# A change to a kernel

A Trainium2 kernel in Tile. Each change is traced through the code before it is run; then its result is given, and at the end why.

## The inputs

From the reference program:

~~~python
D_MODEL = 1024
BATCH = 1
SEQ = 1024
DEPTH = 1
HEAD_DIM = 64
RWKV_HEADS = 8
RWKV_WIDTH = RWKV_HEADS * HEAD_DIM
ATT_HEADS = 8
ATT_WIDTH = ATT_HEADS * HEAD_DIM
IDX_HEADS = 8
IDX_DIM = 64
DECAY_RANK = 64
AAA_RANK = 64
GATE_RANK = 128
MAX_TOPK = 256
Q_BLOCK = 128
ROPE_THETA = 10000.0
D_FF = ((8 * D_MODEL // 3 + 255) // 256) * 256
NORM_EPS = 1e-6
LNX_EPS = 64e-5
RWKV_COLS = 3 * RWKV_WIDTH + DECAY_RANK + AAA_RANK + GATE_RANK
ATT_COLS = 3 * ATT_WIDTH
IDX_COLS = IDX_HEADS * IDX_DIM + IDX_DIM + IDX_HEADS
GATE_COLS = 2 * D_MODEL
IN_COLS = RWKV_COLS + ATT_COLS + IDX_COLS + GATE_COLS
kernel_name = "hybrid_rwkv7_dsa_gated_block"
_drawn_inputs = setup_inputs
def setup_inputs(seed: int = 0) -> dict:
    key = jax.random.key(seed)
    ks = jax.random.split(key, 24)
    nrm = lambda k, shape, s: jax.random.normal(k, shape, jnp.float32) * s
    return {
        "x": jax.random.normal(ks[0], (BATCH, SEQ, D_MODEL), jnp.float32),
        "norm1_g": 1.0 + nrm(ks[1], (D_MODEL,), 0.05),
        "w_in": nrm(ks[2], (D_MODEL, IN_COLS), D_MODEL ** -0.5),
        "tshift_mu": jax.random.uniform(ks[3], (RWKV_COLS,), jnp.float32),
        "w_decay_up": nrm(ks[4], (DECAY_RANK, RWKV_WIDTH), 0.5 * DECAY_RANK ** -0.5),
        "w0": nrm(ks[5], (RWKV_WIDTH,), 0.5),
        "a_up": nrm(ks[6], (AAA_RANK, RWKV_WIDTH), 0.5 * AAA_RANK ** -0.5),
        "a0": nrm(ks[7], (RWKV_WIDTH,), 0.5),
        "g_up": nrm(ks[8], (GATE_RANK, RWKV_WIDTH), GATE_RANK ** -0.5),
        "k_k": 0.85 + nrm(ks[9], (RWKV_WIDTH,), 0.05),
        "k_a": 1.0 + nrm(ks[10], (RWKV_WIDTH,), 0.05),
        "r_k": nrm(ks[11], (RWKV_HEADS, HEAD_DIM), 0.1),
        "lnx_g": 1.0 + nrm(ks[12], (RWKV_WIDTH,), 0.05),
        "lnx_b": nrm(ks[13], (RWKV_WIDTH,), 0.01),
        "w_o_rwkv": nrm(ks[14], (RWKV_WIDTH, D_MODEL), RWKV_WIDTH ** -0.5),
        "w_o_att": nrm(ks[15], (ATT_WIDTH, D_MODEL), ATT_WIDTH ** -0.5),
        "w_out": nrm(ks[16], (D_MODEL, D_MODEL), D_MODEL ** -0.5),
        "norm2_g": 1.0 + nrm(ks[17], (D_MODEL,), 0.05),
        "w_ffn_in": nrm(ks[18], (D_MODEL, 2 * D_FF), D_MODEL ** -0.5),
        "w_ffn_out": nrm(ks[19], (D_FF, D_MODEL), D_FF ** -0.5),
        "normf_g": 1.0 + nrm(ks[20], (D_MODEL,), 0.05),
    }
def setup_inputs(seed=0):
    import zlib
    import numpy as np
    out = dict(_drawn_inputs(seed))
    spreads = {}
    factors = {'w_decay_up': 2.862, 'k_k': 50.771, 'k_a': 2.728, 'lnx_g': 3.531, 'lnx_b': 25.071}
    for name, (base, spread) in spreads.items():
        noise = np.random.default_rng([zlib.crc32(name.encode()), seed]).standard_normal(out[name].shape)
        drawn = base * np.exp(spread * noise) if base else spread * noise
        out[name] = __import__('jax').numpy.asarray(drawn.astype(out[name].dtype))
    for name, factor in factors.items():
        out[name] = (out[name] * factor).astype(out[name].dtype)
    return out
~~~

## The kernel

This version passes the check below. Parts that the changes do not touch are left out, as marked.

~~~python
import math
from collections import deque
from contextlib import ExitStack
import numpy as np
import concourse.bass as bass
import concourse.tile as tile
from concourse import mybir
from concourse._compat import with_exitstack
F32 = mybir.dt.float32
F32R = mybir.dt.float32r
BF16 = mybir.dt.bfloat16
U32 = mybir.dt.uint32
AF = mybir.ActivationFunctionType
ALU = mybir.AluOpType
AX = mybir.AxisListType
D = 1024
S = 1024
HT = 512
NFF = 22
GROUPS = [(0, 8), (8, 8), (16, 6)]
TOPK = 256
C1 = math.exp(-0.5)
NEG = -3.0e38
BIG = 1.0e30
CT_R, CT_K, CT_V, CT_WA, CT_GD = 0, 4, 8, 12, 13
CT_Q, CT_AK, CT_AV = 14, 18, 22
CT_IQ, CT_IK = 26, 30
CT_GA, CT_GB = 31, 39
NCT = 47
P_N1, P_N2, P_NF, P_MU, P_W0, P_A0, P_KK, P_KA, P_LG, P_LB, P_RK = 0, 8, 16, 24, 38, 42, 46, 50, 54, 58, 62
NPAR = 66
K_ID, K_ONE, K_CAUS, K_BO = range(4)
@with_exitstack
def block_kernel(ctx: ExitStack, tc: tile.TileContext, ins: dict, outT: bass.AP, stop=None, dbg=None):
    nc = tc.nc
    V, A, G, T, SY = nc.vector, nc.scalar, nc.gpsimd, nc.tensor, nc.sync
    cp = ctx.enter_context(tc.tile_pool(name="cp", bufs=1))
    wp = ctx.enter_context(tc.tile_pool(name="wp", bufs=2))
    tp = ctx.enter_context(tc.tile_pool(name="tp", bufs=4))
    dp = ctx.enter_context(tc.tile_pool(name="dp", bufs=1, space=bass.MemoryType.DRAM))
    psA = ctx.enter_context(tc.tile_pool(name="psA", bufs=3, space=bass.MemoryType.PSUM))
    psM = ctx.enter_context(tc.tile_pool(name="psM", bufs=5, space=bass.MemoryType.PSUM))
    kc = cp.tile([128, 2, 128], F32, name="kc")
    SY.dma_start(kc, ins["consts"][:, 0:2, :])
    ident, ones = kc[:, K_ID, :], kc[:, K_ONE, :]
    par = cp.tile([128, NPAR], F32, name="par")
    SY.dma_start(par, ins["params"])
    omu = cp.tile([128, 14], F32, name="omu")
    V.tensor_scalar(omu, par[:, P_MU:P_MU + 14], -1.0, 1.0, op0=ALU.mult, op1=ALU.add)
    hb = cp.tile([128, 16], F32, name="hb")
# ... lines 51 to 53 left out
    mhalf = cp.tile([128, 16], F32, name="mhalf")
    V.memset(mhalf, -0.5)
    widx = cp.tile([128, 8, 8], F32, name="widx")
    halo = cp.tile([128, 14], F32, name="halo")
    def scratch(name, shape):
        return [dp.tile(shape, F32, name=f"{name}{h}") for h in range(2)]
    d_rw = {ct: dp.tile([n, 128, S], F32, name=f"d_rw{ct}")
# ... lines 61 to 66 left out
    d_g = scratch("d_g", [16, 128, HT])
    d_h = scratch("d_h", [8, 128, HT])
    d_ya = scratch("d_ya", [4, 128, HT])
    d_yb = scratch("d_yb", [4, 128, HT])
    d_n = [dp.tile([64, 32, 32], F32, name=f"d_n{q}") for q in range(4)]
    d_w = [dp.tile([64, 32, 32], F32, name=f"d_w{q}") for q in range(4)]
    def acc():
        return psA.tile([128, HT], F32, tag="acc", name="acc")
    def mix():
        return psM.tile([128, HT], F32, tag="mix", name="mix")
    def tmp():
        return tp.tile([128, HT], F32, tag="tmp", name="tmp")
    def split(hi, lo, x):
        A.activation(hi, x, AF.Copy)
        V.tensor_tensor(lo, x, hi.bitcast(F32), op=ALU.subtract)
    def weights(src, nk=8):
        with tc.high_priority():
            st = wp.tile([128, nk, 128], F32, tag="wst", name="wst", bufs=3)
            SY.dma_start(st, src)
            hi = wp.tile([128, nk, 128], F32R, tag="whi", name="whi")
            lo = wp.tile([128, nk, 128], F32R, tag="wlo", name="wlo")
            split(hi, lo, st)
        return hi, lo
    def mm3(ps, w, act, nk=8, wk=0, ak=0, tok=None):
        whi, wlo = w
        ahi, alo = act
        tok = slice(0, HT) if tok is None else tok
        for k in range(nk):
            T.matmul(ps, whi[:, wk + k, :], ahi[:, ak + k, tok], start=k == 0, stop=False)
            T.matmul(ps, whi[:, wk + k, :], alo[:, ak + k, tok], start=False, stop=False)
            if k % 2:
                yield 4
        for k in range(nk):
            T.matmul(ps, wlo[:, wk + k, :], ahi[:, ak + k, tok], start=False, stop=k == nk - 1)
            if k % 4 == 3 or k == nk - 1:
                yield k % 4 + 1
    fill = deque()
    credit = [0]
    def pump(n):
        credit[0] += n
        while credit[0] > 0 and fill:
            try:
                credit[0] -= next(fill[0])
            except StopIteration:
                fill.popleft()
        if not fill:
            credit[0] = 0
    def run(*gens):
        for g in gens:
            for _ in g:
                pass
    def blend(a, b, n, m):
        a, b = iter(a), iter(b)
        while a is not None or b is not None:
            for _ in range(n):
                if a is not None:
                    y = next(a, None)
                    if y is None:
                        a = None
                    else:
                        yield y
            for _ in range(m):
                if b is not None:
                    y = next(b, None)
                    if y is None:
                        b = None
                    else:
                        yield y
    def act_tiles(pool, tag, tags=None):
        hi, lo = ((tags or (f"{tag}hi", f"{tag}lo"))[i] for i in range(2))
        return (pool.tile([128, 8, HT], F32R, tag=hi, name=f"{tag}hi"),
                pool.tile([128, 8, HT], F32R, tag=lo, name=f"{tag}lo"))
    def opened(side, name, **kw):
        stack = ExitStack()
        return stack, stack.enter_context(tc.tile_pool(name=name, bufs=1, side=side, reuse_waits="tile", **kw))
    class Sumsq:
        def __init__(self, h):
            self.h = h
            self.acc = tp.tile([128, HT], F32, tag="sacc", name="sacc", bufs=1)
        def add(self, k):
            if k == 0:
                A.activation(self.acc, self.h[:, 0, :], AF.Square)
            else:
                sq = tmp()
                A.activation(sq, self.h[:, k, :], AF.Square)
                V.tensor_tensor(self.acc, self.acc, sq, op=ALU.add)
        def apply(self, gcol, emit):
            h = self.h
            yield -10
            ss = mix()
            for t in range(4):
                T.matmul(ss[:, 2 * t:2 * t + 2], self.acc[:, t * 128:(t + 1) * 128], ones[:, 0:2],
                         start=True, stop=True)
            rs = tp.tile([128, 8], F32, tag="rs", name="rs", bufs=1)
            V.tensor_scalar(rs, ss[:, 0:8], 1.0 / D, 1e-6, op0=ALU.mult, op1=ALU.add)
            rs2 = tp.tile([128, 8], F32, tag="rs2", name="rs2", bufs=1)
            G.tensor_tensor(rs2, rs, mhalf[:, 0:8], op=ALU.pow)
            dg = tmp()
            for t in range(4):
                V.tensor_scalar(dg[:, t * 128:(t + 1) * 128], ident, rs2[:, 2 * t:2 * t + 1], None, op0=ALU.mult)
            yield -18
            rb = mix()
            for t in range(4):
                T.matmul(rb[:, t * 128:(t + 1) * 128], ones, dg[:, t * 128:(t + 1) * 128], start=True, stop=True)
            for k in range(8):
                u = tmp()
                V.scalar_tensor_tensor(u, h[:, k, :], par[:, gcol + k:gcol + k + 1], rb, op0=ALU.mult, op1=ALU.mult)
                emit(k, u)
            yield -16
        def split(self, gcol, tiles):
            hi, lo = tiles
            return self.apply(gcol, lambda k, u: split(hi[:, k, :], lo[:, k, :], u))
    def load_x(half, pool, tag):
        h = pool.tile([128, 8, HT], F32, tag=tag, name="h")
        src = ins["xT"][:, half * HT:(half + 1) * HT].rearrange("(k p) t -> p k t", p=128)
        for j in range(8):
            SY.dma_start(h[:, j, :], src[:, j, :])
        return h
    def norm1(half, pool, u):
        sq = Sumsq(load_x(half, pool, f"h{half}"))
        for k in range(8):
            sq.add(k)
        run(sq.split(P_N1, u))
    def proj(ct, us, out, off=0, between=None):
        w = weights(ins["w_in"][ct])
        for half, u in enumerate(us):
            if half == 1 and between:
                between()
            ps = acc()
            o = off if half == 0 else 0
            yield from mm3(ps[:, :HT - o], w, u, tok=slice(o, HT))
            out(half, ps)
    def stage(pool, dt=F32):
        return pool.tile([128, 2, HT], dt, tag="stg", name="stg", bufs=2)
    def proj_rwkv(us, pj):
        for g0, n in ((CT_WA, 1), (CT_GD, 1), (CT_K, 4), (CT_R, 4), (CT_V, 4)):
            for j in range(n):
                ct = g0 + j
                st = stage(pj)
                mu = par[:, P_MU + ct:P_MU + ct + 1]
                pss = []
                def out(half, ps):
                    s = st[:, half, :]
                    A.activation(s, ps, AF.Copy, scale=omu[:, ct:ct + 1])
                    V.scalar_tensor_tensor(s[:, 1:], ps[:, :HT - 1], mu, s[:, 1:], op0=ALU.mult, op1=ALU.add)
                    if half == 0:
                        A.activation(halo[:, ct:ct + 1], ps[:, HT - 1:HT], AF.Copy)
                    else:
                        V.scalar_tensor_tensor(s[:, 0:1], halo[:, ct:ct + 1], mu, s[:, 0:1],
                                               op0=ALU.mult, op1=ALU.add)
                yield from proj(ct, us, out)
                SY.dma_start(d_rw[g0][j], st.rearrange("p h t -> p (h t)"))
    def rope(cs, ps, half, off=0, scale=1.0, rows=128):
        n = HT - off
        t0 = half * HT + off
        dst, s = tmp(), tmp()
        for j in range(rows // 32):
            A.activation(s[32 * j:32 * j + 32, :n], ps[32 * (j ^ 1):32 * (j ^ 1) + 32, :n], AF.Copy, scale=scale)
        r = slice(0, rows)
        V.scalar_tensor_tensor(dst[r, :n], ps[r, :n], scale, cs[r, 0, t0:t0 + n], op0=ALU.mult, op1=ALU.mult)
        V.tensor_tensor(s[r, :n], s[r, :n], cs[r, 1, t0:t0 + n], op=ALU.mult)
        V.tensor_tensor(dst[r, :n], dst[r, :n], s[r, :n], op=ALU.add)
        return dst
    def stack(st, x, n):
        for e in range(2):
            a, b = slice(64 * e, 64 * e + 64), slice(64 - 64 * e, 128 - 64 * e)
            A.activation(st[a, e, :n], x[a, :n], AF.Copy)
            V.tensor_tensor(st[b, e, :n], x[a, :n], st[a, e, :n].bitcast(F32), op=ALU.subtract)
    def proj_idx(us, pj, cp2, cs, between):
        raws = []
        def out_k(half, ps):
            raw = cp2.tile([128, HT], F32, tag=f"raw{half}", name="raw")
            A.activation(raw, ps, AF.Copy)
            raws.append(raw)
            ik = rope(cs, ps, half, rows=64)
            kst = stage(pj, F32R)
            split(kst[0:64, 0, :], kst[0:64, 1, :], ik[0:64, :])
            SY.dma_start(d_ik[half].rearrange("c p t -> p c t"), kst[0:64, :, :].bitcast(F32))
        yield from proj(CT_IK, us, out_k, between=between)
        off = 256
        for j in range(4):
            def out_q(half, ps):
                o = off if half == 0 else 0
                st = stage(pj, F32R)
                stack(st, rope(cs, ps, half, o), HT - o)
                SY.dma_start(d_iq[half][2 * j:2 * j + 2, :, o:].rearrange("h p t -> p h t"),
                             st[:, :, :HT - o].bitcast(F32))
            yield from proj(CT_IQ + j, us, out_q, off=off)
        for half in range(2):
            pt = mix()
# ... lines 257 to 261 left out
            yield 4
    def proj_qkv(us, pj, cs):
        for j in range(4):
            def out_k(half, ps):
                kst = stage(pj, F32R)
                split(kst[:, 0, :], kst[:, 1, :], rope(cs, ps, half))
                SY.dma_start(d_k[half][j:j + 5:4].rearrange("c p t -> p c t"), kst.bitcast(F32))
            yield from proj(CT_AK + j, us, out_k)
        for j in range(4):
            def out_q(half, ps):
                st = stage(pj, F32R)
                stack(st, rope(cs, ps, half, scale=0.125), HT)
                SY.dma_start(d_q[half][2 * j:2 * j + 2].rearrange("h p t -> p h t"), st.bitcast(F32))
            yield from proj(CT_Q + j, us, out_q)
        def flip(raw, half, j):
            pt = mix()
            for t in range(4):
                T.transpose(pt[:, t * 128:(t + 1) * 128], raw[:, t * 128:(t + 1) * 128], ident)
            st = stage(pj)
            A.activation(st[:, 0, :], pt, AF.Copy)
            SY.dma_start(d_v[half][:, :, j * 128:(j + 1) * 128].rearrange("t p c -> p t c"),
                         st[:, 0, :].rearrange("p (t c) -> p t c", t=4))
        prev = []
        for j in range(4):
            def out_v(half, ps):
                if prev:
                    flip(*prev.pop())
                raw = tmp()
                A.activation(raw, ps, AF.Copy)
                prev.append((raw, half, j))
            yield from proj(CT_AV + j, us, out_v)
        yield -6
        flip(*prev.pop())
        yield 4
    def proj_gates(half, u):
        for g in range(16):
            def out(_, ps):
                t = tmp()
                A.activation(t, ps, AF.Tanh, scale=0.5)
                SY.dma_start(d_g[half][g], t)
            yield from proj(CT_GA + g, [u], out)
    state = cp.tile([128, 4, 64], F32, tag="S", name="S", bufs=2)
    V.memset(state, 0.0)
    sref = [state]
    def rwkv_consts(p):
        blk = p.tile([128, 128], F32, name="blk")
        SY.dma_start(blk, ins["consts"][:, K_BO, :])
        cmask = p.tile([128, 192], F32, name="cmask")
        SY.dma_start(cmask, ins["cmask"])
        wup = p.tile([128, 512], F32, name="wup")
        SY.dma_start(wup, ins["wa_up"])
        gup = p.tile([128, 512], F32, name="gup")
        SY.dma_start(gup, ins["g_up"])
        rmask = p.tile([128, 256], F32, name="rmask")
        SY.dma_start(rmask, ins["rmask"])
        ind2 = p.tile([128, 2], F32, name="ind2")
        SY.dma_start(ind2, ins["ind2"])
        ind8 = p.tile([8, 512], F32, name="ind8")
        SY.dma_start(ind8, ins["ind8"])
        return blk, cmask, wup, gup, rmask, ind2, ind8
    def rwkv(half, p, consts):
        blk, cmask, wup, gup, rmask, ind2, ind8 = consts
        def t4(tag, shape=(128, 4, 256)):
            return p.tile(list(shape), F32, tag=tag, name=tag)
        for q in range(2 * half, 2 * half + 2):
            c0 = q % 2 * 256
            def load(tag, ct, n):
                t = p.tile([128, n, 256], F32, tag=tag, name=tag)
                SY.dma_start(t, d_rw[ct][:, :, q * 256:(q + 1) * 256].rearrange("c p t -> p c t"))
                return t
# ... lines 332 to 335 left out
            v = load("v", CT_V, 4)
            pump(16)
            th = wa[0:64, :]
            A.activation(th, wa[0:64, :], AF.Tanh)
            L = t4("x1")
            for c in range(2):
                ps = mix()
                for e in range(2):
# ... lines 344 to 346 left out
                    A.activation(L[:, ct, :], ps[:, e * 256:(e + 1) * 256], AF.Tanh, scale=0.5,
                                 bias=hb[:, ct:ct + 1])
            ta = t4("x2")
            for c in range(2):
                ps = mix()
                for e in range(2):
# ... lines 353 to 355 left out
                    A.activation(ta[:, ct, :], ps[:, e * 256:(e + 1) * 256], AF.Tanh, scale=0.5,
                                 bias=hb[:, 4 + ct:5 + ct])
            sg = gd
            A.activation(sg, gd, AF.Tanh, scale=0.5)
# ... lines 360 to 363 left out
            P = p.tile([128, 4, 4, 65], F32, tag="P", name="P")
# ... lines 365 to 369 left out
            PC = p.tile([128, 4, 4], F32, tag="PC", name="PC")
# ... lines 371 to 380 left out
            UV = [p.tile([128, 2, 512], F32, tag=f"UV{i}", name="UV") for i in range(2)]
# ... lines 382 to 392 left out
            nr = p.tile([128, 16], F32, tag="nr", name="nr")
            V.tensor_scalar(nr, ps[:, 0:16], 1e-24, None, op0=ALU.max)
            nr2 = p.tile([128, 16], F32, tag="nr2", name="nr2")
            G.tensor_tensor(nr2, nr, mhalf, op=ALU.pow)
            pump(26)
            ps = mix()
            for t in range(2):
                T.transpose(ps[0:8, t * 128:(t + 1) * 128], nr2[:, t * 8:(t + 1) * 8], ident)
            nrT = p.tile([8, 256], F32, tag="nrT", name="nrT")
            A.activation(nrT, ps[0:8, 0:256], AF.Copy)
            pump(6)
            for c in range(2):
                ps = mix()
# ... lines 406 to 411 left out
            AR = p.tile([128, 4, 4, 2, 64], F32, tag="AR", name="AR")
# ... lines 413 to 419 left out
            BK = [p.tile([128, 2, 2, 4, 64], F32, tag=f"BK{c}", name="BK") for c in range(2)]
# ... lines 421 to 432 left out
            bon = v
            pump(40)
            for c in range(2):
                ps = mix()
                for e in range(2):
                    ct = 2 * c + e
                    T.matmul(ps[:, e * 256:(e + 1) * 256], blk, rk[:, ct, :], start=True, stop=True)
                V.tensor_tensor(bon[:, 2 * c:2 * c + 2, :], v[:, 2 * c:2 * c + 2, :],
                                ps.rearrange("p (c t) -> p c t", c=2), op=ALU.mult)
            MT = []
            for c in range(4):
                pr, pa = divmod(c, 2)
                m = p.tile([128, 8, 128], F32, tag=f"x{c}", name="MT")
                pss = [mix(), mix()]
                for hh in range(4):
                    for g in range(2):
                        h = 2 * hh + g
                        ct, ro = h // 2, slice((h % 2) * 64, (h % 2) * 64 + 64)
                        T.matmul(pss[g][:, hh * 128:(hh + 1) * 128],
                                 BK[ct // 2][ro, ct % 2, pr, 2 * pa:2 * pa + 2, :].rearrange("p s t -> p (s t)"),
                                 AR[ro, ct, c, :, :].rearrange("p s t -> p (s t)"), start=True, stop=True)
                for g in range(2):
                    V.tensor_tensor(m[:, g::2, :], pss[g].rearrange("p (h t) -> p h t", h=4),
                                    cmask[:, 64 - 64 * pa:192 - 64 * pa].unsqueeze(1).to_broadcast([128, 4, 128]),
                                    op=ALU.mult)
                MT.append(m)
                ba = 64 - 64 * pa
                for b in range(2):
                    i0 = (c * 2 + b) * 8
                    SY.dma_start(d_n[q][i0:i0 + 8].rearrange("h s t -> s h t"),
                                 m[ba + 32 * b:ba + 32 * b + 32, :, ba + 32 * b:ba + 32 * b + 32])
            NAT = []
            for pr in range(2):
                n = p.tile([128, 2, 512], F32, tag=f"x{4 + pr}", name="NAT")
                for pa in range(2):
                    ps = mix()
                    for ct in range(4):
                        T.transpose(ps[:, ct * 128:(ct + 1) * 128],
                                    BK[ct // 2][:, ct % 2, pr, 2 * pa:2 * pa + 2, :].rearrange("p s t -> p (s t)"),
                                    ident)
                    A.activation(n[:, pa, :], ps, AF.Copy)
                NAT.append(n)
            pump(150)
            N = p.tile([64, 32, 32], F32, tag="x6", name="N")
            SY.dma_start(N, d_n[q])
            W = p.tile([64, 32, 32], F32, tag="x7", name="W")
            V.tensor_scalar(W, N, -1.0, None, op0=ALU.mult)
            V.memset(W.rearrange("p a b -> p (a b)")[:, 0:1024:33], 1.0)
            tw = p.tile([64, 256], F32, tag="tw", name="tw")
            for l in range(1, 31):
                m = 31 - l
                o = tw[:, 0:l * m].rearrange("p (a b) -> p a b", a=l)
                V.tensor_tensor(o, W[:, 0:l, l:l + 1].to_broadcast([64, l, m]),
                                N[:, l:l + 1, l + 1:32].to_broadcast([64, l, m]), op=ALU.mult)
                V.tensor_tensor(W[:, 0:l, l + 1:32], W[:, 0:l, l + 1:32], o, op=ALU.subtract)
            SY.dma_start(d_w[q], W)
            TT = p.tile([128, 2, 8, 64], F32, tag="BK0", name="TT")
            TZ = p.tile([128, 2, 2, 8, 32], F32, tag="BK1", name="TZ")
            for pa in range(2):
                ba = 64 - 64 * pa
                V.memset(TT[ba + 32:ba + 64, :, :, 0:32], 0.0)
                for pr in range(2):
                    for b in range(2):
                        i0 = ((pr * 2 + pa) * 2 + b) * 8
                        SY.dma_start(TT[ba + 32 * b:ba + 32 * b + 32, pr, :, 32 * b:32 * b + 32],
                                     d_w[q][i0:i0 + 8].rearrange("h j i -> j h i"))
                    V.transpose(TZ[ba:ba + 32, 0, pr, :, :], TT[ba:ba + 32, pr, :, 0:32])
            both = [(h, pa, 64 - 64 * pa, 64 * pa) for h in range(8) for pa in range(2)]
            hd = [(h, h // 2, slice((h % 2) * 64, (h % 2) * 64 + 64), slice(h * 64, h * 64 + 64)) for h in range(8)]
            for pr in range(2):
                ps = mix()
                for h, pa, ba, kb in both:
                    T.matmul(ps[ba + 32:ba + 64, h * 32:(h + 1) * 32], MT[2 * pr + pa][ba:ba + 32, h, ba + 32:ba + 64],
                             TZ[ba:ba + 32, 0, pr, h, :], start=True, stop=True)
                for ba in (64, 0):
                    A.activation(TZ[ba + 32:ba + 64, 1, pr, :, :],
                                 ps[ba + 32:ba + 64, 0:256].rearrange("p (h t) -> p h t", h=8), AF.Copy)
            def inner(pr):
                ps = mix()
                for h, pa, ba, kb in both:
                    hc = hd[h][3]
                    T.matmul(ps[ba:ba + 64, hc], MT[2 * pr + pa][kb:kb + 64, h, ba:ba + 64],
                             UV[pr][kb:kb + 64, pa, hc], start=True, stop=True)
                rhs = p.tile([128, 512], F32, tag="rhs", name="rhs")
                A.activation(rhs, ps, AF.Copy)
                return rhs
            rhs = inner(0)
            pump(4)
            for pr in range(2):
                ps = mix()
# ... lines 523 to 528 left out
            def finish(pr, yc, y2):
# ... lines 530 to 536 left out
                for ct in range(4):
                    A.activation(yT[:, ct, :], pt[:, ct * 128:(ct + 1) * 128], AF.Identity,
                                 scale=par[:, P_LG + ct:P_LG + ct + 1], bias=par[:, P_LB + ct:P_LB + ct + 1])
                V.tensor_tensor(yT, yT, bon[:, :, pr * 128:(pr + 1) * 128], op=ALU.add)
                V.tensor_tensor(yT, yT, pg.rearrange("p (c t) -> p c t", c=4), op=ALU.mult)
                SY.dma_start(d_ya[half][:, :, c0 + pr * 128:c0 + (pr + 1) * 128].rearrange("c p t -> p c t"), yT)
            late = None
            for pr in range(2):
                yb = p.tile([128, 2, 512], F32, tag=("P", "x6")[pr], name="yb")
                yc, y2 = yb[:, 0, :], yb[:, 1, :]
                for pa in range(2):
# ... lines 548 to 555 left out
                    for g in range(2):
# ... lines 557 to 559 left out
                        A.activation(y2.rearrange("p (c g t) -> p c g t", c=4, g=2)[kb:kb + 64, :, g, :],
                                     a4[kb:kb + 64], AF.Copy)
                    pump(6)
                    ps = mix()
                    for h, ct, ro, hc in hd:
# ... lines 565 to 570 left out
                    else:
                        pump(6)
                    ps = mix()
                    for h, ct, ro, hc in hd:
                        T.matmul(ps[ro, ct * 64:ct * 64 + 64], NAT[pr][:, pa, hc], UV[pr][:, pa, hc],
                                 start=True, stop=True)
                    new = cp.tile([128, 4, 64], F32, tag="S", name="S", bufs=2)
# ... lines 578 to 580 left out
                    if pa == 0:
                        pump(7)
                py = mix()
                for h, pa, ba, kb in both:
# ... lines 585 to 589 left out
                mn = p.tile([128, 8], F32, tag="mn", name="mn", bufs=2)
# ... lines 591 to 596 left out
                vr = p.tile([128, 8], F32, tag="vr", name="vr", bufs=2)
                V.tensor_reduce(vr, y2.rearrange("p (h t) -> p h t", h=8), axis=AX.X, op=ALU.add)
                V.tensor_scalar(vr, vr, 1.0 / 64, 64e-5, op0=ALU.mult, op1=ALU.add)
                rs = p.tile([128, 8], F32, tag="yrs", name="yrs", bufs=2)
                G.tensor_tensor(rs, vr, mhalf[:, 0:8], op=ALU.pow)
                V.tensor_tensor(yh, yh, rs.unsqueeze(2).to_broadcast([128, 8, 64]), op=ALU.mult)
                late = pr, yc, y2
            pump(40)
            finish(*late)
    def pieces(n):
        m = -(-n // 512)
        return [(i * (n // m), n // m) for i in range(m)]
    blocks_of = [range(4 * h, 4 * h + 4) for h in range(2)]
    def masks(bp):
        caus = bp.tile([128, 128], F32, name="caus")
        SY.dma_start(caus, ins["consts"][:, K_CAUS, :])
        bias = {}
        for b in range(8):
            bias[b] = bp.tile([128, (b + 1) * 128], BF16, name=f"bias{b}")
            if b < 2:
                V.memset(bias[b], 0.0)
                V.tensor_scalar(bias[b][:, b * 128:], caus, BIG / 3.0e38, None, op0=ALU.mult)
        return caus, bias
    def scores(p, caus):
        ik = p.tile([128, 2, S], F32R, name="ik")
        for h in range(2):
            for e in range(2):
                SY.dma_start(ik[64 * e:64 * e + 64, :, h * HT:(h + 1) * HT].bitcast(F32),
                             d_ik[h].rearrange("c p t -> p c t"))
        sc = {}
        for b in range(2, 8):
            n = (b + 1) * 128
            iq = p.tile([128, 8, 128], F32R, tag="iq", name="iq", bufs=2)
            o = (b % 4) * 128
            SY.dma_start(iq.bitcast(F32), d_iq[b // 4][:, :, o:o + 128].rearrange("h p t -> p h t"))
            s = p.tile([128, n], F32, tag=f"sc{b}", name="sc")
            for c, w in pieces(n):
                for h in range(8):
                    ps = mix()
                    for i in range(2):
                        T.matmul(ps[:, :w], iq[:, h, :], ik[:, i, c:c + w], start=i == 0, stop=i == 1)
                    rl = p.tile([128, 512], F32, tag="rl", name="rl", bufs=3)
                    A.activation(rl[:, :w], ps[:, :w], AF.Relu)
                    if h == 0:
                        V.tensor_scalar(s[:, c:c + w], rl[:, :w], widx[:, b, 0:1], 0.0, op0=ALU.mult, op1=ALU.add)
                    else:
                        V.scalar_tensor_tensor(s[:, c:c + w], rl[:, :w], widx[:, b, h:h + 1], s[:, c:c + w],
                                               op0=ALU.mult, op1=ALU.add)
                    pump(2)
            V.tensor_tensor(s[:, n - 128:n], s[:, n - 128:n], caus, op=ALU.add)
            sc[b] = s
        return sc
    def select(p, scs, bias):
        blocks, sc = list(scs), list(scs.values())
        nb, nk = len(blocks), S
        def small(tag, dt=F32):
            return p.tile([128, nb], dt, tag=tag, name=tag)
        Tk = small("Tk", U32)
        V.memset(Tk, 0)
        mk = small("mk", U32)
        V.memset(mk, 0x80000000)
        cnt = small("cnt")
        junk = p.tile([128, nk], BF16, tag="junk", name="junk")
        f = small("f", U32)
        kb = small("kb", U32)
        for bit in range(31, -1, -1):
            V.scalar_tensor_tensor(f, Tk, 1 << bit, mk, op0=ALU.bitwise_or, op1=ALU.bitwise_xor)
            for i, s in enumerate(sc):
                V.tensor_scalar(junk[:, :s.shape[1]], s, f.bitcast(F32)[:, i:i + 1], None, op0=ALU.is_ge,
                                op1=ALU.add, accum_out=cnt[:, i:i + 1])
            V.tensor_scalar(kb, cnt, TOPK - 0.5, float(1 << bit), op0=ALU.is_ge, op1=ALU.mult)
            V.tensor_tensor(Tk, Tk, kb, op=ALU.bitwise_or)
            pump(38)
            if bit == 31:
                neg = small("neg")
                V.tensor_scalar(neg, cnt, TOPK - 0.5, float(0x7fffff00), op0=ALU.is_lt, op1=ALU.mult)
                negu = small("negu", U32)
                V.tensor_copy(negu, neg)
                V.tensor_tensor(mk, mk, negu, op=ALU.bitwise_or)
                V.tensor_scalar(negu, negu, 8, None, op0=ALU.logical_shift_right)
                V.tensor_tensor(mk, mk, negu, op=ALU.bitwise_or)
        V.tensor_tensor(f, Tk, mk, op=ALU.bitwise_xor)
        tau = f.bitcast(F32)
        for i, s in enumerate(sc):
            n = s.shape[1]
            t, r = tau[:, i:i + 1], cnt[:, i:i + 1]
            eq = p.tile([128, nk], F32, tag="eq", name="eq")
            V.tensor_scalar(eq[:, :n], s, t, None, op0=ALU.is_equal)
            V.tensor_scalar(junk[:, :n], s, t, None, op0=ALU.is_gt, op1=ALU.add, accum_out=r)
            V.tensor_scalar(r, r, -1.0, TOPK + 0.5, op0=ALU.mult, op1=ALU.add)
            pre = p.tile([128, nk], F32, tag="pre", name="pre")
            V.tensor_tensor_scan(pre[:, :n], eq[:, :n], eq[:, :n], 0.0, op0=ALU.add, op1=ALU.max)
            V.scalar_tensor_tensor(eq[:, :n], pre[:, :n], r, eq[:, :n], op0=ALU.is_le, op1=ALU.mult)
            V.scalar_tensor_tensor(eq[:, :n], s, t, eq[:, :n], op0=ALU.is_gt, op1=ALU.add)
            V.tensor_scalar(bias[blocks[i]], eq[:, :n], BIG, -BIG, op0=ALU.mult, op1=ALU.add)
    def attend(half, p, bias):
        blocks, nk = blocks_of[half], (half + 1) * HT
        ind = p.tile([2, 128], F32, tag="ind", name="ind")
        SY.dma_start(ind, ins["ind2t"])
        def load(hp):
            k = p.tile([128, 2, 2, nk], F32R, tag="k", name="k", bufs=2)
# ... lines 698 to 702 left out
            q = p.tile([128, 2, HT], F32R, tag="q", name="q", bufs=1 + half)
            SY.dma_start(q.bitcast(F32), d_q[half][2 * hp:2 * hp + 2].rearrange("h p t -> p h t"))
            v = p.tile([128, nk // 128, 128], F32, tag="v", name="v", bufs=2)
# ... lines 706 to 708 left out
        def logits(hp, bi, e, kqv, sm):
# ... lines 710 to 712 left out
            L = p.tile([128, nk], F32, tag="L", name="L", bufs=4)
            mx = p.tile([128, 2], F32, tag="mx", name="mx", bufs=4)
            last = -NEG
            for ci, (c, w) in enumerate(pieces(n)):
                ps = mix()
                for i in range(2):
                    T.matmul(ps[:, :w], q[:, e, bi * 128:(bi + 1) * 128], k[:, i, e, c:c + w],
                             start=i == 0, stop=i == 1)
                V.tensor_tensor_reduce(L[:, c:c + w], ps[:, :w], bias[b][:, c:c + w], -1.0, last,
                                       ALU.add, ALU.min, mx[:, ci:ci + 1])
                last = mx[:, ci:ci + 1]
            A.activation(L[:, :n], L[:, :n], AF.Exp, scale=-1.0, bias=last, accum_out=sm[:, bi, e:e + 1])
            return L
        def turn(bi, L):
            b, pts = blocks[bi], []
            for c in range(0, b + 1, 4):
                w = min(4, b + 1 - c)
                ps = mix()
                for j in range(w):
                    T.transpose(ps[:, j * 128:(j + 1) * 128], L[:, (c + j) * 128:(c + j + 1) * 128], ident)
                pt = p.tile([128, 4, 128], F32, tag="pt", name="pt", bufs=4 + 4 * half)
                A.activation(pt[:, :w, :], ps[:, :w * 128].rearrange("p (j t) -> p j t", j=w), AF.Copy)
                pts.append(pt)
            return pts
        def values(bi, pts, kqv, py):
            b, v = blocks[bi], kqv[2]
            for j in range(b, -1, -1):
                for e in range(2):
                    T.matmul(py[64 * e:64 * e + 64, bi * 128:(bi + 1) * 128], v[:, j, 64 * e:64 * e + 64],
                             pts[e][j // 4][:, j % 4, :], start=j == b, stop=j == 0)
        def close1(sm):
            ri = p.tile([128, 4, 2], F32, tag="ri", name="ri", bufs=2)
            V.reciprocal(ri, sm)
            return ri
        def close2(ri):
            pr = mix()
            for bi in range(4):
                T.transpose(pr[0:2, bi * 128:(bi + 1) * 128], ri[:, bi, :], ident)
            rt = tmp()
            A.activation(rt[0:2, :], pr[0:2, :], AF.Copy)
            return rt
        def close3(rt, py, hp):
            pb = mix()
            T.matmul(pb, ind, rt[0:2, :], start=True, stop=True)
            rb = tmp()
            A.activation(rb, pb, AF.Copy)
            V.tensor_tensor(rb, py, rb, op=ALU.mult)
            SY.dma_start(d_yb[half][hp], rb)
# ... lines 761 to 763 left out
        for i in range(len(units) + 2):
            if i < len(units):
                hp, bi = units[i]
                if bi == 0:
                    kqv[hp] = load(hp)
                    sms[hp] = p.tile([128, 4, 2], F32, tag="sm", name="sm", bufs=3)
                Ls[i] = []
            for e in range(2):
                if i < len(units):
                    Ls[i].append(logits(hp, bi, e, kqv[hp], sms[hp]))
                    yield 5
                if 0 <= i - 1 < len(units):
                    ptss.setdefault(i - 1, []).append(turn(units[i - 1][1], Ls[i - 1][e]))
                    yield 4
            if i >= 2:
                hp2, bi2 = units[i - 2]
                if bi2 == 0:
                    pys[hp2] = mix()
                values(bi2, ptss.pop(i - 2), kqv[hp2], pys[hp2])
                if bi2 == 3:
                    ri = close1(sms[hp2])
                yield 4
                if bi2 == 3:
                    closing.append((2, hp2, ri))
                elif closing:
                    stage_, hp3, x = closing.pop()
                    if stage_ == 2:
                        closing.append((3, hp3, close2(x)))
                    else:
                        close3(x, pys[hp3], hp3)
        while closing:
            yield -6
            stage_, hp3, x = closing.pop()
            if stage_ == 2:
                closing.append((3, hp3, close2(x)))
            else:
                close3(x, pys[hp3], hp3)
    def merge(half, zp, zs):
        yt = yhi, ylo = act_tiles(zp, "y", ("s0", "s1"))
        mt = act_tiles(zp, "m", ("s2", "s3"))
        for j in range(8):
            t = tmp()
            SY.dma_start(t, (d_ya if j < 4 else d_yb)[half][j % 4])
            split(yhi[:, j, :], ylo[:, j, :], t)
        yield -30
        for d in range(8):
            w = weights(ins["w_o"][d])
            ga, gb = tmp(), tmp()
            SY.dma_start(ga, d_g[half][d])
            SY.dma_start(gb, d_g[half][8 + d])
            pa = acc()
            yield from mm3(pa, w, yt, nk=4)
            V.scalar_tensor_tensor(ga, ga, 1.0, pa, op0=ALU.add, op1=ALU.mult)
            pb = acc()
            yield from mm3(pb, w, yt, nk=4, wk=4, ak=4)
            V.scalar_tensor_tensor(gb, gb, 1.0, pb, op0=ALU.add, op1=ALU.mult)
            V.tensor_tensor(ga, ga, gb, op=ALU.add)
            V.tensor_scalar(ga, ga, 0.5, None, op0=ALU.mult)
            split(mt[0][:, d, :], mt[1][:, d, :], ga)
        yield -10
        h = load_x(half, zp, "s0")
        sq = Sumsq(h)
        for d in range(8):
            ps = acc()
            yield from mm3(ps, weights(ins["w_out"][d]), mt)
            V.tensor_tensor(h[:, d, :], h[:, d, :], ps, op=ALU.add)
            SY.dma_start(d_h[half][d], h[:, d, :])
            sq.add(d)
        zs.append(act_tiles(zp, "z", ("s1", "s2")))
        yield from sq.split(P_N2, zs[0])
    def ffn_in(f, z, gi):
        g0, gn = GROUPS[gi]
        for j in range(gn):
            pg = acc()
            yield from mm3(pg, weights(ins["w_ffn_in"][2 * (g0 + j)]), z)
            t = tmp()
            A.activation(t, pg, AF.Tanh, scale=0.5)
            V.scalar_tensor_tensor(t, t, 1.0, pg, op0=ALU.add, op1=ALU.mult)
            pu = acc()
            yield from mm3(pu, weights(ins["w_ffn_in"][2 * (g0 + j) + 1]), z)
            V.scalar_tensor_tensor(t, t, 0.5, pu, op0=ALU.mult, op1=ALU.mult)
            split(f[0][:, j, :], f[1][:, j, :], t)
    def ffn_out(half, zp, f, gi):
        gn = GROUPS[gi][1]
        final = gi == len(GROUPS) - 1
        if final:
            h = zp.tile([128, 8, HT], F32, tag="s1", name="h")
            sq = Sumsq(h)
        for d in range(8):
            w = weights(ins["w_fo1"][d] if final else ins["w_fo0"][gi, d], gn)
            t = h[:, d, :] if final else tmp()
            SY.dma_start(t, d_h[half][d])
            ps = acc()
            yield from mm3(ps, w, f, nk=gn)
            V.tensor_tensor(t, t, ps, op=ALU.add)
            if final:
                sq.add(d)
            else:
                SY.dma_start(d_h[half][d], t)
        if final:
            yield from sq.apply(P_NF, lambda k, u: SY.dma_start(
                outT[k * 128:(k + 1) * 128, half * HT:(half + 1) * HT], u))
    def ffn(half, zp, zs, kept):
        for gi in range(len(GROUPS)):
            f = act_tiles(zp, "f", ("s3", "s0"))
            yield from ffn_in(f, zs[0], gi)
            if gi < len(GROUPS) - 1:
                yield from ffn_out(half, zp, f, gi)
        kept.append(f)
    def chain(*gens):
        for g in gens:
            yield from g
    ctx.enter_context(tc.manual_schedule(engines={mybir.EngineType.PE}))
    su, us = [], []
    for half in (1, 0):
        st, up = opened("left", f"up{half}")
        su.append(st)
        us.insert(0, act_tiles(up, f"u{half}"))
    sb, bp = opened("right", "bp")
    caus, bias = masks(bp)
    sc_, cp2 = opened("right", "cs")
    cs = cp2.tile([128, 2, S], F32, name="cs")
    sx = [opened("right", f"xp{half}") for half in range(2)]
    norm1(0, sx[0][1], us[0])
    SY.dma_start(cs, ins["rope"])
    spj, pj = opened("left", "pj")
    run(proj_idx(us, pj, cp2, cs, lambda: norm1(1, sx[1][1], us[1])))
    for st, _ in reversed(sx):
        st.close()
    ss, sp = opened("right", "se")
    fill.append(chain(proj_rwkv(us, pj), proj_qkv(us, pj, cs), proj_gates(0, us[0])))
    pump(72)
    scs = scores(sp, caus)
    select(sp, scs, bias)
    run(*fill)
    fill.clear()
    ss.close()
    sc_.close()
    spj.close()
    su.pop().close()
    sr, rp = opened("right", "rw")
    consts = rwkv_consts(rp)
    with tc.tile_pool(name="at0", bufs=1, side="right", reuse_waits="tile") as ap:
        fill.append(blend(attend(0, ap, bias), proj_gates(1, us[1]), 2, 2))
        rwkv(0, rp, consts)
        run(*fill)
        fill.clear()
    su.pop().close()
    (sz0, zp0), z0, f0 = opened("left", "zp0"), [], []
    fill.append(chain(merge(0, zp0, z0), ffn(0, zp0, z0, f0)))
    rwkv(1, rp, consts)
    sr.close()
    with tc.tile_pool(name="at1", bufs=1, side="right", reuse_waits="tile") as ap:
        for n in attend(1, ap, bias):
            pump(max(n, 0))
        run(*fill)
        fill.clear()
    sb.close()
    (sz1, zp1), z1, f1 = opened("right", "zp1"), [], []
    run(merge(1, zp1, z1), ffn_out(0, zp0, f0[0], 2), ffn(1, zp1, z1, f1))
    run(ffn_out(1, zp1, f1[0], 2))
    sz1.close()
    sz0.close()
def _consts():
    i = np.arange(128)
    p, f = i[:, None], i[None, :]
    k = np.zeros((128, 4, 128), np.float32)
    k[:, K_ID] = p == f
    k[:, K_ONE] = 1.0
    k[:, K_CAUS] = np.where(f <= p, 0.0, NEG)
    k[:, K_BO] = (p // 64) == (f // 64)
    return k
def _rope():
    inv = (np.float32(1.0) / np.power(np.float32(10000.0), np.arange(32, dtype=np.float32) * np.float32(2.0)
                                      / np.float32(64.0))).astype(np.float32)
    ang = (np.arange(S, dtype=np.float32)[:, None] * inv[None, :]).astype(np.float32).astype(np.float64)
    r = np.zeros((128, 2, S), np.float32)
    r[:, 0] = np.tile(np.cos(ang).T, (4, 1))
    r[:, 1] = np.tile(np.concatenate([-np.sin(ang).T, np.sin(ang).T]), (2, 1))
    return r
def _layout(x, norm1_g, w_in, tshift_mu, w_decay_up, w0, a_up, a0, g_up, k_k, k_a, r_k,
            lnx_g, lnx_b, w_o_rwkv, w_o_att, w_out, norm2_g, w_ffn_in, w_ffn_out, normf_g):
    def cols(w):
        k, c = w.shape
        return np.ascontiguousarray(w.reshape(k // 128, 128, c // 128, 128).transpose(2, 1, 0, 3))
    def vec(v):
        return v.reshape(-1, 128).T
    a = {}
    a["xT"] = np.ascontiguousarray(x.reshape(S, D).T)
    o_att, o_idx, o_gate = 1792, 1792 + 1536, 1792 + 1536 + 584
    w = np.concatenate([w_in[:, :o_att], w_in[:, o_att:o_idx], w_in[:, o_idx:o_gate],
                        np.zeros((D, 56), w_in.dtype), w_in[:, o_gate:]], axis=1)
    a["w_in"] = cols(w)
    a["params"] = np.ascontiguousarray(np.concatenate(
        [vec(v) for v in (norm1_g, norm2_g, normf_g, tshift_mu, w0, a0, k_k, k_a, lnx_g, lnx_b, r_k.reshape(-1))],
        axis=1))
    a["consts"] = _consts()
    a["rope"] = _rope()
    s, t = np.arange(128)[:, None] % 64, np.arange(192)[None, :] % 64
    a["cmask"] = np.where((np.arange(192)[None, :] // 64) == 1, s <= t, s < t).astype(np.float32)
    a["wa_up"] = np.ascontiguousarray(np.concatenate([w_decay_up, a_up], axis=0))
    a["g_up"] = np.ascontiguousarray(g_up)
    a["rmask"] = np.tile((np.arange(256) % 64 != 0).astype(np.float32), (128, 1))
# ... lines 967 to 977 left out
def kernel(**inputs):
    import concourse.bacc as bacc
    from concourse.bass_utils import run_bass_kernel_spmd
    arrays = _layout(**{k: np.asarray(v) for k, v in inputs.items()})
    nc = bacc.Bacc("TRN2", target_bir_lowering=False, num_devices=1)
    ins = {k: nc.dram_tensor(f"in_{k}", v.shape, mybir.dt.from_np(v.dtype), kind="ExternalInput").ap()
           for k, v in arrays.items()}
    out = nc.dram_tensor("out_T", (D, S), F32, kind="ExternalOutput").ap()
    with tile.TileContext(nc) as tc:
        block_kernel(tc, ins, out)
    r = run_bass_kernel_spmd(nc, [{f"in_{k}": v for k, v in arrays.items()}], core_ids=[0])
# ... lines 989 to 991 left out
~~~

## The check

Each version is built for the chip and then run in the instruction-level simulator with its race detector on. The run must end, and the outputs must be finite and agree with the reference within bounds. A version can fail by a data race, a semaphore race, a deadlock, NaN or inf, wrong values, a read of memory that it has not written, or a refusal by the build. The simulator fills memory that was never written with NaN and refuses most reads of bytes that still belong to an earlier tile. Tile gives a tile its slot at its first write; tiles of one tag take their slots in the order in which the code first writes them, while other ready work may be reordered; a deadlock over slots is found when the kernel is built. The race detector takes semaphore waits and drains, with what follows from them, as order. Queue order serves between TensorE's matmuls and transposes, except in the row-tile case below; on another engine it does not order a compute instruction's write after an earlier compute instruction's read, whatever the distance. It also counts as data races, when nothing orders them, two engines on one PSUM bank and 32-partition quadrant, reads included; two matmuls from different row tiles of one tiling mode into one bank and quadrant; and two Pool instructions in which different Q7 cores both read or both write the same 16 partitions, the cores being counted from each operand's start partition. A wait on an engine's compute instruction covers its earlier compute instructions. Most reads of SBUF or PSUM bytes last written under another tensor's name are refused, padding included.

## Change 1, to the kernel above

~~~diff
--- before.py
+++ after.py
@@ -106,7 +106,7 @@
         credit[0] += n
         while credit[0] > 0 and fill:
             try:
-                credit[0] -= next(fill[0])
+                credit[0] -= abs(next(fill[0]))
             except StopIteration:
                 fill.popleft()
         if not fill:
@@ -115,6 +115,10 @@
         for g in gens:
             for _ in g:
                 pass
+    def run_over(gen):
+        for n in gen:
+            if n < 0:
+                pump(-n)
     def blend(a, b, n, m):
         a, b = iter(a), iter(b)
         while a is not None or b is not None:
@@ -152,7 +156,7 @@
                 V.tensor_tensor(self.acc, self.acc, sq, op=ALU.add)
         def apply(self, gcol, emit):
             h = self.h
-            yield -10
+            yield -18
             ss = mix()
             for t in range(4):
                 T.matmul(ss[:, 2 * t:2 * t + 2], self.acc[:, t * 128:(t + 1) * 128], ones[:, 0:2],
@@ -164,7 +168,7 @@
             dg = tmp()
             for t in range(4):
                 V.tensor_scalar(dg[:, t * 128:(t + 1) * 128], ident, rs2[:, 2 * t:2 * t + 1], None, op0=ALU.mult)
-            yield -18
+            yield -26
             rb = mix()
             for t in range(4):
                 T.matmul(rb[:, t * 128:(t + 1) * 128], ones, dg[:, t * 128:(t + 1) * 128], start=True, stop=True)
@@ -172,7 +176,7 @@
                 u = tmp()
                 V.scalar_tensor_tensor(u, h[:, k, :], par[:, gcol + k:gcol + k + 1], rb, op0=ALU.mult, op1=ALU.mult)
                 emit(k, u)
-            yield -16
+            yield -12
         def split(self, gcol, tiles):
             hi, lo = tiles
             return self.apply(gcol, lambda k, u: split(hi[:, k, :], lo[:, k, :], u))
@@ -472,7 +476,7 @@
                                     ident)
                     A.activation(n[:, pa, :], ps, AF.Copy)
                 NAT.append(n)
-            pump(150)
+            pump(215 + 25 * half)
             N = p.tile([64, 32, 32], F32, tag="x6", name="N")
             SY.dma_start(N, d_n[q])
             W = p.tile([64, 32, 32], F32, tag="x7", name="W")
@@ -891,36 +895,46 @@
     for st, _ in reversed(sx):
         st.close()
     ss, sp = opened("right", "se")
-    fill.append(chain(proj_rwkv(us, pj), proj_qkv(us, pj, cs), proj_gates(0, us[0])))
+    fill.append(chain(proj_rwkv(us, pj), proj_qkv(us, pj, cs)))
     pump(72)
     scs = scores(sp, caus)
+    fill.append(proj_gates(0, us[0]))
     select(sp, scs, bias)
-    run(*fill)
-    fill.clear()
     ss.close()
     sc_.close()
     spj.close()
-    su.pop().close()
     sr, rp = opened("right", "rw")
     consts = rwkv_consts(rp)
-    with tc.tile_pool(name="at0", bufs=1, side="right", reuse_waits="tile") as ap:
-        fill.append(blend(attend(0, ap, bias), proj_gates(1, us[1]), 2, 2))
-        rwkv(0, rp, consts)
-        run(*fill)
-        fill.clear()
+    at0 = []
+    def att0():
+        su.pop().close()
+        at0.append(opened("right", "at0"))
+        gates = proj_gates(1, us[1])
+        for _ in range(16):
+            yield next(gates)
+        yield from blend(attend(0, at0[0][1], bias), gates, 2, 2)
+    fill.append(att0())
+    rwkv(0, rp, consts)
+    run(*fill)
+    fill.clear()
+    at0[0][0].close()
     su.pop().close()
     (sz0, zp0), z0, f0 = opened("left", "zp0"), [], []
     fill.append(chain(merge(0, zp0, z0), ffn(0, zp0, z0, f0)))
     rwkv(1, rp, consts)
     sr.close()
     with tc.tile_pool(name="at1", bufs=1, side="right", reuse_waits="tile") as ap:
+        pump(90)
         for n in attend(1, ap, bias):
-            pump(max(n, 0))
+            pump(abs(n))
         run(*fill)
         fill.clear()
     sb.close()
     (sz1, zp1), z1, f1 = opened("right", "zp1"), [], []
-    run(merge(1, zp1, z1), ffn_out(0, zp0, f0[0], 2), ffn(1, zp1, z1, f1))
+    fill.append(ffn_out(0, zp0, f0[0], 2))
+    run_over(merge(1, zp1, z1))
+    fill.append(ffn(1, zp1, z1, f1))
+    run(*fill)
     run(ffn_out(1, zp1, f1[0], 2))
     sz1.close()
     sz0.close()
~~~

### Trace

1. The diff, hunk by hunk.
   - `pump`: a generator's yield is now charged by its absolute value, so negative yields consume credit.
   - `run_over`: new. It drives a generator and pumps `fill` only on negative yields.
   - `apply`: the yields become -18, -26 and -12. The tiles near them are `self.acc` (tag "sacc"), "rs", "rs2", `dg`, `u` and two `mix` banks.
   - `rwkv`: `pump(150)` becomes `pump(215 + 25 * half)`.
   - Main part, first phase: `proj_gates(0, us[0])` is a separate fill entry, and the `run(*fill)` before `ss.close()` is gone.
   - Main part, second phase: `att0` closes up0 and opens pool at0 inside the generator.
   - Main part, at1: `pump(90)` is added, and `pump(abs(n))` replaces `pump(max(n, 0))`.
   - Main part, tail: `ffn_out(0, zp0, f0[0], 2)` becomes fill under `merge(1, zp1, z1)`; `ffn(1, ...)` follows. The shared tags are "acc", "wst", "whi", "wlo", "tmp", "sacc", "rs", "rs2" and "mix".

2. Charging by absolute value. Before, a -10 yield raised the credit and the loop went on; now it lowers it. The loop still ends when credit is not positive or `fill` is empty. Only the amount of interleaving changes.

3. Is proj_rwkv plus proj_qkv finished before `sc_.close()` and `spj.close()`? Both write "stg" tiles of `pj`, and qkv reads `cs`.
   - One mm3 with nk=8 yields 4 four times, then 4 twice: 24. A `proj` over two halves is 48.
   - proj_rwkv has 14 column tiles: 672. proj_qkv has 12: 576, plus 6 and 4 gives 586. The total is 1258.
   - Credit supplied: 72. In `scores`, `pieces` gives 1, 1, 2, 2, 2, 2 = 10 pieces, times 8 heads times 2 = 160. `select` gives 32 × 38 = 1216. The sum is 1448.
   - 1448 exceeds 1258 by 190, so the chain is exhausted in `select` and the gates (16 × 24 = 384) are about half done. The remaining gates use only `weights`, `acc`, `tmp` and `us[0]`, whose pool up0 is still open. This closes.

4. Does `att0` close pools in stack order? `su` holds up1 then up0, and `su.pop()` takes up0. `att0` is started only when the gates(0) entry has raised StopIteration or has been run through by `run(*fill)`, so `us[0]` has no later reader. On the left the top is then up0, since pj is closed. On the right at0 lies over rw; `at0[0][0].close()` comes before `sr.close()`. The `run(*fill)` after `rwkv(0, ...)` guarantees that `at0` is filled. For space, up0 (two tiles of 16 KiB per partition) goes before at0 comes, so the two do not add.

5. In `att0`, `next(gates)` is called 16 times, fewer than the 96 yields of `proj_gates(1, ...)` (6 per gate). No StopIteration escapes. `blend` then takes the partly used generator. `iter` of a generator is itself, so nothing is lost.

6. The changed pump in `rwkv` and at1. Under `rwkv(1, ...)` the fill is merge(0) then ffn(0) for the three groups; ffn calls `ffn_out` only for gi 0 and 1, where `final` is false. So only merge(0) builds a `Sumsq` there, and no second "sacc" tile is live. After at1, `run(*fill)` finishes ffn(0) and `kept.append(f)` has been executed, so `f0[0]` exists.

7. Tail, arguments: `ffn(1, zp1, z1, f1)` reads `zs[0]` lazily, after merge(1) has appended it. `run(*fill)` completes the partly run `ffn_out(0)` first, then ffn(1). `f1[0]` exists for the last line. As Python this is sound.

8. Tail, the "sacc" tag. `Sumsq.__init__` has `self.acc = tp.tile([128, HT], F32, tag="sacc", name="sacc", bufs=1)`: one slot, in the shared pool `tp`. Both `ffn_out(0, ..., 2)` (with `final` true, `sq = Sumsq(h)`) and merge(1) (`sq = Sumsq(h)` after `yield -10`) build one. Can both be live? Trace the credits.
   - Entering, credit is 0 or slightly negative, since the late yields of ffn(0) are 4 each.
   - merge(1) does `yield -30`, so `pump(30)`. `GROUPS[2]` has gn = 6; mm3 with nk=6 yields 4, 4, 4, then 4, 2: 18 per d. d=0 uses 18, and the next `next` runs `sq.add(0)`: `A.activation(self.acc, ...)`, the first write of ffn_out's sacc, taking the only slot. Then d=1 yields 4, 4, 4, reaching 30.
   - merge runs its eight `w_o` rounds with positive yields, which `run_over` does not pump on.
   - merge does `yield -10`: ffn_out yields 4, 2, then does `sq.add(1)`, then 4. About 40 of its 144 is spent and it stands in d=2.
   - merge then builds its own `Sumsq`, and at its d=0 writes `A.activation(self.acc, self.h[:, 0, :], AF.Square)`. This is the second tile's first write. The slot's owner still has adds for k = 2..7 and the four `ss` matmuls in `apply` ahead of it, so the write must wait for its release.

9. Does reordering rescue it? The non-PE engines may run other ready work, but `ctx.enter_context(tc.manual_schedule(engines={mybir.EngineType.PE}))` keeps TensorE in written order. After its d loop merge enters `apply`: `yield -18` pumps ffn_out to about 58 of 144, inside d=3. Then merge emits
   `T.matmul(ss[:, 2 * t:2 * t + 2], self.acc[:, t * 128:(t + 1) * 128], ones[:, 0:2], ...)`.
   This reads merge's sacc. ffn_out's matmuls for the rest of d=3 to d=7, and its own `ss` matmuls, come later on TensorE.

10. The cycle: merge's `ss` matmul waits for merge's sacc; merge's sacc waits for the slot; the slot waits for ffn_out's `ss` matmul; that stands behind merge's `ss` matmul in the TensorE order. A small negative starting credit does not alter this: ffn_out's `sq.add(0)` needs more than 18 of 40, and its `apply` would need 144 before merge's. In the earlier order merge(1) ended before `ffn_out(0)` began, so the two tiles never overlapped.

11. Remaining places, briefly. "rs", "rs2" and `dg` in merge's apply are not shared with ffn_out before its own apply. `h` of ffn_out is in zp0 "s1" and merge's in zp1 "s0", so they are separate pools. `d_h[0]` and `d_h[1]` are separate tensors. Two open accumulation groups lie in separate `acc` tiles, hence separate banks. Nothing there fails earlier.

12. Weighing: the first phases hold by count (1448 against 1258) and by pool order. The single "sacc" slot, demanded by two interleaved `Sumsq` objects with TensorE in written order, makes a cycle on every schedule. Since slots are given when the kernel is built, the forecast is that the build finds a deadlock there before anything is simulated.

Verdict before the run: it deadlocks (chance of passing: 4 in 100).

### Result

The version deadlocked.

~~~text
DeadlockException: Deadlock detected!
Tile sacc_12140 (needed by I-12174, InstActivation from kernel.py::152) is waiting for a slot of tag 'sacc' (without tag= or offset=, a tile's tag is its name) of pool 'tp' (bufs=1); all of that tag's slots are held by sacc_11724.
Tile tmp_12352 (needed by I-12353, InstActivation from kernel.py::155) is waiting for a slot of tag 'tmp' (without tag= or offset=, a tile's tag is its name) of pool 'tp' (bufs=4); all of that tag's slots are held by tmp_12208, tmp_12244, tmp_12280, tmp_12316.
Tile whi_12560 (needed by I-12562, InstActivation from kernel.py::80) is waiting for a slot of tag 'whi' (without tag= or offset=, a tile's tag is its name) of pool 'wp' (bufs=2); all of that tag's slots are held by whi_12449, whi_12493.
Tile wst_12694 (needed by I-12695, InstDMACopy from kernel.py::85) is waiting for a slot of tag 'wst' (without tag= or offset=, a tile's tag is its name) of pool 'wp' (bufs=3); all of that tag's slots are held by wst_12558, wst_12588, wst_12618.
If the tiles on a line above must be live at the same time, raise bufs= for their tag or give some of them another tag.
  line 1000, in kernel: with tile.TileContext(nc) as tc:
~~~

## Trying a fix

Steps 8 to 10 found this: sacc_12140, merge(1)'s, waits for sacc_11724, `ffn_out`'s; the full tmp, whi and wst tags are likely stalled behind it. A repair can use a second accumulator; "s2", dead by the final `ffn_out`, supplies it without enlarging `tp`.

~~~diff
--- before.py
+++ after.py
@@ -147,5 +147,4 @@
         def __init__(self, h):
             self.h = h
-            self.acc = tp.tile([128, HT], F32, tag="sacc", name="sacc", bufs=1)
         def add(self, k):
             if k == 0:
@@ -189,4 +188,5 @@
     def norm1(half, pool, u):
         sq = Sumsq(load_x(half, pool, f"h{half}"))
+        sq.acc = tp.tile([128, HT], F32, tag="sacc", name="sacc", bufs=1)
         for k in range(8):
             sq.add(k)
@@ -828,4 +828,5 @@
         h = load_x(half, zp, "s0")
         sq = Sumsq(h)
+        sq.acc = tp.tile([128, HT], F32, tag="sacc", name="sacc", bufs=1)
         for d in range(8):
             ps = acc()
@@ -854,4 +855,5 @@
             h = zp.tile([128, 8, HT], F32, tag="s1", name="h")
             sq = Sumsq(h)
+            sq.acc = zp.tile([128, HT], F32, tag="s2", name="facc")
         for d in range(8):
             w = weights(ins["w_fo1"][d] if final else ins["w_fo0"][gi, d], gn)
~~~

The final `ffn_out` now accumulates in its own pool's "s2", whose z tile had its last reader in `ffn_in`, so merge(1) gets "sacc" at once and no space is added. merge(1) pumps about 96 of the 144 units, so the two `apply` bodies never share "rs". One held `whi` and one held `acc` leave one and two slots for merge. A fault in the earlier regrouped phases, hidden by the build failure, remains the main risk. Chance of passing: 82 in 100.

The patched version passed the check.

The pass confirms that the two running sums were the fault and that the regrouped phases hold; the patched version was not run on a chip. The patch cures the fault and keeps the overlap and the whole change, with no added order. That "s2" costs no room follows from the printed shapes. The `Sumsq` in `norm1` and `merge` keep the one "sacc" slot, each used after the other, so no other place needs mending.

## Why change 1 failed

The rule that decides is Tile's slot order with the code's own settings: `bufs=1` gives tag "sacc" one slot, first writes of a tag are served in written order, and `manual_schedule` holds PE to written order. Before the change, `run(merge(1, zp1, z1), ffn_out(0, zp0, f0[0], 2), ...)` drained one generator before starting the next, so one sum was always dead when the other was first written.

On a chip. The build stops while the instructions are being ordered, so no program exists and nothing reaches a chip.

The trace in hindsight. The forecast was right. Steps 8 to 10 decided it, and their counts (18 per d, 30, 40, 58 of 144) recount correctly; so does 1448 against 1258 in step 3.

Step 11 is false on `dg`: "not shared with ffn_out before its own apply". `dg = tmp()` uses the tag "tmp", and `ffn_out`'s `sq.add(d)` calls `tmp()` for every k above 0. The `tmp` wait that the message lists, which the trace did not foresee, is likely a different matter: its numbers and its line 155 fit merge's own squares, which cannot be added and released while merge's sum has no slot. With the sum placed, that tag's four slots suffice, as the patched version shows. The sharing of "rs" and "rs2" is as stated.

The patched version settles that the pool closings in `att0` and the leftover gates in steps 3 to 5 pass the check.

To carry over. When a change interleaves two generators that used to run one after the other, list every tag in shared pools that both write, with its `bufs`, and count the yields to see whether its slots are all held by live tiles at the next first write. Such a wait is harmless unless the release depends in turn on the tile that waits. With TensorE in written order, check that the matmul releasing the slot is not written behind one that needs it.
